# A change to a kernel

A Trainium2 kernel in raw Bass. Each change is traced through the code before it is run; then its result is given, and at the end why.

## The inputs

From the reference program:

~~~python
D_MODEL = 1024
BATCH = 1
SEQ = 4096
DEPTH = 1
CHUNK = 64
N_MIXERS = 4
HEAD_DIM = 64
W_MIX = D_MODEL
N_HEADS = W_MIX // HEAD_DIM
N_KV_HEADS = 4
KV_W = N_KV_HEADS * HEAD_DIM
SWA_WINDOW = 128
SWA_PREV_CHUNKS = SWA_WINDOW // CHUNK - 1
CHUNK_PREV = 8
REL_CLIP = 128
CONV_WIDTH = 3
N_MEM = 256
MEM_HEADS = 4
MEM_HEAD_DIM = 128
MEM_W = MEM_HEADS * MEM_HEAD_DIM
BRANCH_W = W_MIX + MEM_W
DECAY_LORA = 64
ICLR_LORA = 64
RWKV_HEADS = N_HEADS
RWKV_HEAD_DIM = HEAD_DIM
GN_EPS = 64e-5
NORM_EPS = 1e-6
NEG_INF = -1e30
P_A = 3 * W_MIX
P_B = W_MIX + 2 * KV_W
P_C = 3 * W_MIX
P_D = 3 * W_MIX + DECAY_LORA + ICLR_LORA
P_MIX = (P_A, P_B, P_C, P_D)
kernel_name = 'interleaved_chunk_causal_hybrid_trunk'
_drawn_inputs = setup_inputs
def setup_inputs(seed: int = 0) -> dict:
    key = jax.random.key(seed)
    ks = jax.random.split(key, 26)
    f32 = jnp.float32
    def nrm(k, shape, scale):
        return jax.random.normal(k, shape, f32) * scale
    n_a, n_b, n_c, n_d = _n_of(0), _n_of(1), _n_of(2), _n_of(3)
    extra = BRANCH_W + MEM_W
    return {
        'x': nrm(ks[0], (BATCH, SEQ, D_MODEL), 1.0),
        'mem': nrm(ks[1], (BATCH, N_MEM, D_MODEL), 1.0),
        'pre_norm': 1.0 + nrm(ks[2], (DEPTH, D_MODEL), 0.1),
        'post_norm': 1.0 + nrm(ks[3], (DEPTH, D_MODEL), 0.1),
        'mem_norm': 1.0 + nrm(ks[4], (DEPTH, D_MODEL), 0.1),
        'w_mem_kv': nrm(ks[5], (DEPTH, D_MODEL, 2 * MEM_W), D_MODEL ** -0.5),
        'w_out': nrm(ks[6], (DEPTH, BRANCH_W, D_MODEL), BRANCH_W ** -0.5),
        'w_in_a': nrm(ks[7], (n_a, D_MODEL, P_A + extra), D_MODEL ** -0.5),
        'conv_a': nrm(ks[8], (n_a, CONV_WIDTH, W_MIX), CONV_WIDTH ** -0.5),
        'w_in_b': nrm(ks[9], (n_b, D_MODEL, P_B + extra), D_MODEL ** -0.5),
        'sinks_b': nrm(ks[10], (n_b, N_HEADS), 1.0),
        'w_in_c': nrm(ks[11], (n_c, D_MODEL, P_C + extra), D_MODEL ** -0.5),
        'relbias_c': nrm(ks[12], (n_c, N_HEADS, 2 * REL_CLIP + 1), 0.5),
        'w_in_d': nrm(ks[13], (n_d, D_MODEL, P_D + extra), D_MODEL ** -0.5),
        'mu_d': jax.random.uniform(ks[14], (n_d, P_D), f32, 0.0, 1.0),
        'w0_d': jax.random.uniform(ks[15], (n_d, W_MIX), f32, -2.0, 4.0),
        'w2_d': nrm(ks[16], (n_d, DECAY_LORA, W_MIX), DECAY_LORA ** -0.5),
        'a0_d': nrm(ks[17], (n_d, W_MIX), 0.5),
        'a2_d': nrm(ks[18], (n_d, ICLR_LORA, W_MIX), ICLR_LORA ** -0.5),
        'kk_d': 0.85 + nrm(ks[19], (n_d, W_MIX), 0.1),
        'ka_d': 1.0 + nrm(ks[20], (n_d, W_MIX), 0.1),
        'rk_d': nrm(ks[21], (n_d, W_MIX), 0.1),
        'lnw_d': 1.0 + nrm(ks[22], (n_d, W_MIX), 0.1),
        'lnb_d': nrm(ks[23], (n_d, W_MIX), 0.02),
    }
def setup_inputs(seed=0):
    import zlib
    import numpy as np
    out = dict(_drawn_inputs(seed))
    spreads = {}
    factors = {'mem_norm': 7.083}
    for name, (base, spread) in spreads.items():
        noise = np.random.default_rng([zlib.crc32(name.encode()), seed]).standard_normal(out[name].shape)
        drawn = base * np.exp(spread * noise) if base else spread * noise
        out[name] = __import__('jax').numpy.asarray(drawn.astype(out[name].dtype))
    for name, factor in factors.items():
        out[name] = (out[name] * factor).astype(out[name].dtype)
    return out
~~~

## The kernel

This version passes the check below. Parts that the changes do not touch are left out, as marked.

~~~python
from contextlib import ExitStack
import concourse.bass as bass
from concourse import mybir
P = 128
D = 1024
SEQ = 4096
T = 512
NT = SEQ // T
SUB = T // P
KT = D // P
HK = KT // 2
CONV = 3
HALO = CONV - 1
MH = 4
HD = 128
NM = 256
MT = NM // P
BR = D + MH * HD
BT = BR // P
HALF = 512
EPS = 1e-6
SCALE = HD ** -0.5
MACROS = NT // 2
PAIRS = 20
PRODUCTS = 7
ALL_PAIRS = MACROS * PAIRS
STEPS = PAIRS * PRODUCTS
DIRECT = 2
UNITS0 = (PAIRS - DIRECT) * PRODUCTS
KINDS = ["m", "m"] + ["c", "u", "b", "g"] * 4 + ["q", "q"]
FIRST_C, FIRST_Q = 2, 18
LAST_ROWS = list(range(18, PAIRS)) + list(range(18))
SECOND_ROWS = list(range(DIRECT, 18)) + list(range(DIRECT)) + list(range(18, PAIRS))
LATE = [PAIRS + SECOND_ROWS.index(n) for n in range(DIRECT)]
LATE_RAW_AT = 96
WARM = (26, 14)
R1, R5, R6, R3, R7, R2, R4, M0, M1 = range(PRODUCTS + 2)
SLOTS = 4
CHUNKS = 6
UNIT = 2 * HALF
X_AFTER = {2: 0, 3: 2, 4: 1, 5: 3}
OUT = MACROS
OUT_PAIRS = NT * SUB // 2
LAST_PAIR = ALL_PAIRS + OUT_PAIRS - 1
FIRST_ORDER = [R1, R5, R6, R3, R7, R2, R4, M0, M1]
OUT_ORDER = [R1, R5, R6, R3, M0, R7, R2, M1, R4]
OUT_STEPS = [(ALL_PAIRS + j, r) for j in range(OUT_PAIRS) for r in (OUT_ORDER if j else FIRST_ORDER)]
OUT_X_AT = {122: R1, 123: R5, 124: R6, 125: R3}
SUMS_MACRO = MACROS - 2
# ... lines 50 to 55 stand in the diff
SCORE_AT = [34 + 79 * n // (HEADS - 1) for n in range(HEADS)]
TURN_AT = [s + 3 for s in SCORE_AT]
WEIGH_AT = [s + 4 for s in SCORE_AT]
ORDER = [(p, r) for p in range(DIRECT, ALL_PAIRS) for r in range(PRODUCTS)]
UNIT_OF = {}
KV_UNIT = {}
for _p, _r in ORDER:
    UNIT_OF[_p, _r] = len(UNIT_OF) + len(KV_UNIT)
    _s = (_p - (MACROS - 1) * PAIRS) * PRODUCTS + _r
    if _s in KV_AT:
        for _h in range(2):
            KV_UNIT[KV_AT.index(_s), _h] = len(UNIT_OF) + len(KV_UNIT)
FIRST_OUT = len(UNIT_OF) + len(KV_UNIT)
for _p, _r in OUT_STEPS:
    UNIT_OF[_p, _r] = len(UNIT_OF) + len(KV_UNIT)
ALL_UNITS = len(UNIT_OF) + len(KV_UNIT)
BUILT = {u: n for n, u in enumerate(sorted([u for (p, r), u in UNIT_OF.items() if p < PAIRS or p in LATE or p >= ALL_PAIRS]
                                           + list(KV_UNIT.values())))}
LOADS = {}
for _u in range(ALL_UNITS):
    if _u not in BUILT:
        LOADS[_u] = sum(1 for v in LOADS if v % SLOTS == _u % SLOTS) + 1
KEPT = {u for (p, r), u in UNIT_OF.items() if p < PAIRS or p in LATE}
def kept_to(u):
    return sum(v in KEPT for v in range(u % SLOTS, u + 1, SLOTS))
X11, X21, X22, X12, G0, G1 = range(6)
FIRST_UNITS = [(p, x) for x in (X11, X21, X12, X22) for p in range(DIRECT)]
FIRST_PLACES = [0, 1, 3, 4, 2, 5, 6, 7]
FIRST = FIRST_UNITS + [(p, x) for half in ((X11, X21), (X12, X22)) for p in range(DIRECT) for x in half]
PLACE, TIMES, WAS = {}, {}, {}
for _i, _p in enumerate(list(range(PAIRS)) + LATE + list(range(ALL_PAIRS, ALL_PAIRS + OUT_PAIRS))):
    for _x in (X11, X21, X22, X12) if _p < ALL_PAIRS else (X11, X21, X22, X12, G0, G1):
        if _p < DIRECT:
            _n = FIRST_PLACES[FIRST_UNITS.index((_p, _x))]
        elif _p < ALL_PAIRS:
            _n = (0, 1, 3, 4, 2, 5)[(4 * (_i - DIRECT) + _x) % CHUNKS]
        elif _x in (X22, G0, G1):
            _n = (2, 4, 5)[((X22, G0, G1).index(_x) + _p) % 3]
        else:
            _n = {X11: 0, X21: 1, X12: 3}[_x]
        _before = [k for k in PLACE if PLACE[k] == _n]
        PLACE[_p, _x], TIMES[_p, _x] = _n, len(_before) + 1
        if _before:
            WAS[_p, _x] = _before[-1]
def row_of(p):
    return {1: SECOND_ROWS, MACROS - 1: LAST_ROWS}.get(p // PAIRS, range(PAIRS))[p % PAIRS]
# ... lines 102 to 105 left out
def built_pair(p):
    if p < PAIRS:
        return p - DIRECT
    return PAIRS - DIRECT + (LATE.index(p) if p in LATE else DIRECT + p - ALL_PAIRS)
# ... lines 110 to 113 left out
def hop_count(m, r):
    return (R2, M0, R3, R5, R6, R7, R4).index(r) + 1 if m == 0 else m * PRODUCTS + r + 1
def trunk(nc, x, x_t, mem, mem_x, in_gains, post_g, conv, w_in, w_kv, w_conv, w_mem, out):
# ... lines 117 to 121 left out
    with ExitStack() as ctx:
# ... lines 123 to 170 left out
        mem_in = at("mem_in", X_AT, [KT, NM])
        mem_hi = at("mem_hi", X_AT + 8 * KB, [KT, NM], f32r)
        mem_lo = at("mem_lo", X_AT + 16 * KB, [KT, NM], f32r)
        raw_kv = [raws[:, 0:2, :], raws[:, 2:4, :]]
        out_sums = raws[:, 0:4, :]
        k_hi = at("k_hi", X_AT, [MH, NM], f32r)
        k_lo = at("k_lo", X_AT + 4 * KB, [MH, NM], f32r)
        probs = at("probs", X_AT + 8 * KB, [2, SUB, NM])
# ... lines 179 to 198 left out
        rs_kept = nc.dram_tensor("rs_kept", [NT + 1, T], f32, kind="Internal").ap()
        spread_rs = [psum[:, 4, :], psum[:, 5, :]]
        kv_out = psum[:, 5, 0:NM]
# ... lines 202 to 208 left out
        mem_kept = nc.dram_tensor("mem_kept", [NT * SUB, P, MH, P], f32, kind="Internal").ap()
        q_kept = nc.dram_tensor("q_kept", [MACROS, MH, 2, P, T], f32, kind="Internal").ap()
        m_kept = nc.dram_tensor("m_kept", [MACROS, MH, 2, P, T], f32, kind="Internal").ap()
        sums_kept = nc.dram_tensor("sums_kept", [4, P, HK, HALF], f32, kind="Internal").ap()
        g_kept = nc.dram_tensor("g_kept", [NT * SUB, 2, P, HK, P], f32, kind="Internal").ap()
# ... lines 214 to 317 left out
        def raw_used(eng, p, x):
            if p < DIRECT:
                eng.wait_ge(first_unit_lo, FIRST_UNITS.index((p, x)) + 1)
# ... lines 321 to 330 left out
        def mix_free(eng, p):
            if p == ALL_PAIRS:
                eng.wait_ge(g_kept_dma, 32 * 4 * MACROS)
# ... lines 334 to 341 left out
            return hop_hi[:, slot, x, :], hop_lo[:, slot, x, :]
        def first_output(n):
            p, x = FIRST[(4 if n < 4 else 8) + n]
            f, t = int(x == X22), n // 4
            return p, f, t, psum[:, (6 + f if p == 0 else 4 + f) if t else p + 2 * f, :]
        TEMP = {R3: u2[:], R7: p5[:], R2: s1[:]}
        def temp(p, r):
            return TEMP[r]
        def silu_count(p, r):
            if p < DIRECT:
                return (6, 8)[p]
            return 4 * count("mg", p) + ORDER_OF[r]
        OF = {R3: 1, R7: 3, R2: 0, R4: 2}
        ORDER_OF = {R3: 1, R7: 2, R2: 3, R4: 4}
        def temp_free(eng, p, r):
            kind = kind_of(p)
            if kind in "qcy":
                eng.wait_ge({R3: c12_done, R7: c22_done, R2: c11_done}[r], seven_to(p))
            elif kind == "m":
                eng.wait_ge(silu_done, silu_count(p, r))
            else:
                eng.wait_ge({"u": z_done, "b": b_used, "g": gated}[kind], 4 * conv_group(p) + ORDER_OF[r])
        def sums_before(p, r):
            return 4 * built_pair(p) + min(r, 4)
        def conv_group(p):
            return (p // PAIRS) * 4 + (row_of(p) - FIRST_C) // 4
        def zb_free(eng, p):
            m = p // PAIRS
            if kind_of(p) == "q":
                if row_of(p) > FIRST_Q:
                    eng.wait_ge(q_kept_dma, 16 * (2 * m + 1))
                elif m < MACROS - 1:
                    eng.wait_ge(tap0_done, 4 * 4 * (m + 1))
                    eng.wait_ge(halo_out, 2 * 4 * (m + 1))
                else:
                    eng.wait_ge(q_kept_dma, 16 * 2 * m)
            elif row_of(p) > FIRST_C:
                eng.wait_ge(tap0_done, 4 * conv_group(p))
                eng.wait_ge(halo_out, 2 * conv_group(p))
            elif m:
                eng.wait_ge(q_kept_dma, 16 * count("q", p))
            else:
                eng.wait_ge(m_kept_dma, 16 * 2)
# ... lines 385 to 391 stand in the diff
            if tile == NT:
                return mem_x.rearrange("(p c) d -> p c d", c=NM // P)[:, c, :]
            return x[tile * T:(tile + 1) * T, :].rearrange("(p c) d -> p c d", c=SUB)[:, c, :]
        @block.sync
        def _(sp):
            def load_raw(p, x):
                if (p, x) in WAS:
                    raw_used(sp, *WAS[p, x])
                if p < ALL_PAIRS:
                    src = w_in[row_of(p), x]
                else:
                    sub = 2 * (p - ALL_PAIRS) + (x in (X21, X22, G1))
                    if x in (G0, G1):
                        for h in range(2):
                            sp.wait_ge(mem_kept_dma[h], 16 * MH // 2 * (sub // SUB + 1))
                        src = flat(mem_kept[sub])
                    else:
                        sp.wait_ge(g_kept_dma, 32 * 4 * (sub // (2 * SUB) + 1))
                        src = flat(g_kept[sub, 1 * (x in (X22, X12))])
                sp.dma_start(raw(p, x), src).then_inc(raw_dma[PLACE[p, x]], 16)
            def load_x(n, m):
                tile, half = n % 2, n // 2
                sp.dma_start(x_in[:, tile, half * HK:(half + 1) * HK, :],
                             x_t[2 * m + tile][:, half * HK:(half + 1) * HK, :]).then_inc(x_dma[n], 16)
            def load_out(r):
                src = {R1: w_conv[0, :, 0:HK, :], R2: w_conv[0, :, HK:, :], R3: w_conv[1, :, HK:, :],
                       R7: sums_kept[0], R4: sums_kept[1], R5: sums_kept[2], R6: sums_kept[3]}[r]
                sp.dma_start(OUT_OF[r], src).then_inc(x_dma[OUT_LOAD[r][0]], 16)
            def load_unit(p, r):
                u = UNIT_OF[p, r]
                slot = u % SLOTS
                sp.wait_ge(unit_done, u - SLOTS + 1)
                if u - SLOTS in KEPT:
                    sp.wait_ge(slot_kept[slot], 16 * kept_to(u - SLOTS))
                sp.dma_start(flat(slots[:, slot, :, :].bitcast(f32)),
                             w_split[row_of(p) * PRODUCTS + r]).then_inc(slot_dma[slot], 16)
            def keep_unit(p, r):
                u = UNIT_OF[p, r]
                slot = u % SLOTS
                sp.wait_ge(w_lo, BUILT[u] + 1)
                sp.dma_start(w_split[row_of(p) * PRODUCTS + r],
                             flat(slots[:, slot, :, :].bitcast(f32))).then_inc(slot_kept[slot], 16)
            def load_first_rows(tile):
# ... lines 435 to 481 left out
            for m in range(1, MACROS):
                for i in range(PAIRS):
                    p = m * PAIRS + i
                    for r in range(PRODUCTS):
# ... lines 486 to 499 left out
                        if m + 1 < MACROS:
# ... lines 501 to 510 left out
                        if now in KV_AT and KV_AT.index(now) + 2 < KV_BLOCKS:
                            load_kv(KV_AT.index(now) + 2)
# ... lines 513 to 531 left out
                            for x in (X11, X21, X22, X12, G0, G1):
                                load_raw(ALL_PAIRS, x)
                    if i in X_AFTER and m + 1 < MACROS:
                        sp.wait_ge(hop_lo_done, (m + 1) * PRODUCTS)
                        load_x(X_AFTER[i], m + 1)
            sp.wait_ge(hop_lo_done, OUT * PRODUCTS + R6 + 1)
            load_out(R4)
            sp.wait_ge(tap0_done, 4 * 4 * MACROS)
            sp.wait_ge(halo_out, 2 * 4 * MACROS)
            sp.dma_start(w_raw[:], w_mem[0]).then_inc(w_mem_dma[0], 16)
            sp.wait_ge(hop_lo_done, OUT * PRODUCTS + R3 + 1)
            sp.dma_start(Y22, w_mem[1]).then_inc(w_mem_dma[1], 16)
            for p in range(ALL_PAIRS + 1, LAST_PAIR + 1):
                for x in (X11, X21, X22, X12, G0, G1):
                    load_raw(p, x)
            n = NT * SUB - 1
            for half in range(2):
                part = slice(half * HALF, (half + 1) * HALF)
                sp.wait_ge(y_final, n + half + 1)
                sp.dma_start(out[n * P:(n + 1) * P, part], x_res[n % XP][:, part]).then_inc(out_last, 16)
            sp.wait_ge(out_last, 32)
        @block.gpsimd
        def _(pool):
            pool.dma_start(gains[:], in_gains).then_inc(small_dma, 16)
            pool.dma_start(conv_w[:], conv).then_inc(small_dma, 16)
            pool.memset(ones[:], 1.0).then_inc(consts_set, 1)
            pool.memset(eps[:], EPS).then_inc(consts_set, 1)
            pool.memset(z_halo[:], 0.0).then_inc(consts_set, 1)
            pool.memset(ident[:], 0.0).then_inc(consts_set, 1)
            pool.wait_ge(consts_set, 4)
            pool.affine_select(out=ident[:], in_=ident[:], compare_op=ALU.not_equal, fill=1.0, base=0,
                               pattern=[[-1, P]], channel_multiplier=1).then_inc(consts_set, 1)
            def load_row(tile, c):
                if tile == 2 and c == 0:
                    pool.wait_ge(first_unit_lo, len(FIRST_UNITS))
                pool.wait_ge(squared, SUB * tile + c)
                pool.dma_start(row[:], rows_of(tile, c)).then_inc(row_dma, 16)
            def spread_wide(tile, n=T):
                pool.wait_ge(rs_done, tile + 1)
                pool.dma_start(rs_kept[tile, 0:n].rearrange("(p c) -> p c", p=P), tok_rs[:, tile % 2, 0:n // P]).then_inc(rs_out_dma, 16)
                pool.wait_ge(rs_out_dma, 16 * (tile - 1))
                pool.wait_ge(normed, KT * tile)
                pool.dma_start(rs_wide[:, 0:n], rs_kept[tile, 0:n].partition_broadcast(P)).then_inc(rs_wide_dma, 16)
# ... lines 575 to 589 stand in the diff
                m, i, kind = p // PAIRS, row_of(p), kind_of(p)
                if kind == "q":
                    pool.wait_ge(c12_done, seven_to(p))
                    pool.wait_ge(c22_done, seven_to(p))
                    pool.wait_ge(c11_done, seven_to(p))
                    pool.wait_ge(copied, count("qcy", p) + 1)
                    pool.dma_start(kept_as(q_kept, m, i - FIRST_Q), zb[:, :, HALO:]).then_inc(q_kept_dma, 16)
                if kind == "m":
                    pool.wait_ge(silu_done, silu_count(p, R4))
                    pool.dma_start(kept_as(m_kept, m, i), zb[:, :, HALO:] if p == 1 else mix[:]).then_inc(m_kept_dma, 16)
                if kind == "g":
                    group = (i - FIRST_C) // 4
                    pool.wait_ge(gated, 4 * (count("g", p) + 1))
                    for f in range(2):
                        pool.dma_start(g_kept[2 * SUB * m:2 * SUB * (m + 1), group // 2, :, group % 2 * 2 + f, :].rearrange("s p n -> p s n"),
                                       flat(mix[:, 2 * f:2 * f + 2, :]).rearrange("p (s n) -> p s n", n=P)).then_inc(g_kept_dma, 16)
            def keep_gated(n):
                t, h = divmod(n, MH)
                pool.wait_ge(mem_gated, n + 1)
                pool.dma_start(mem_kept[t * SUB:(t + 1) * SUB, :, h, :].rearrange("s p n -> p s n"),
                               gated_mem[:, n % 2, :].rearrange("p (s n) -> p s n", n=P)).then_inc(mem_kept_dma[n % 2], 16)
            def out_sums_in(k):
                if k:
                    pool.wait_ge(sums_kept_dma, 16 * k)
                for tile in range(2):
                    pool.dma_start(out_sums[:, 2 * tile:2 * tile + 2, :], w_conv[tile, :, k:KT:HK, :]).then_inc(out_raw_dma, 16)
            def out_sums_out(k):
                pool.wait_ge(out_sum_done, 4 * (k + 1))
                pool.dma_start(sums_kept[:, :, k, :].rearrange("s p n -> p s n"), out_sums).then_inc(sums_kept_dma, 16)
            for p in range((MACROS - 1) * PAIRS):
                m, i = divmod(p, PAIRS)
                for step in range(PRODUCTS * i, PRODUCTS * (i + 1)):
                    rows(m, step)
                keep(p)
                if m == SUMS_MACRO and i in SUMS_AFTER:
                    k = SUMS_AFTER.index(i)
                    if k == 0:
                        pool.wait_ge(w_lo, BUILT[UNIT_OF[LATE[-1], R4]] + 1)
                    if k:
                        out_sums_out(k - 1)
                    if k < HK:
# ... lines 631 to 640 stand in the diff
                    if step == WEIGH_AT[n] + 1:
                        keep_gated(n)
            keep(ALL_PAIRS - 1)
            def load_residual(n):
                if n >= XP:
                    pool.wait_ge(out_dma[n % XP], 16 * (n // XP))
                pool.dma_start(x_res[n % XP], x[n * P:(n + 1) * P, :]).then_inc(x_res_dma[n % XP], 16)
            for h in range(2):
                pool.wait_ge(mem_kept_dma[h], 16 * HEADS // 2)
            pool.dma_start(post_gain[:], post_g).then_inc(post_dma, 16)
            pool.wait_ge(w_mem_lo, 1)
            load_residual(0)
            load_residual(1)
            for n in range(NT * SUB - 1):
                if n + 2 < NT * SUB:
                    load_residual(n + 2)
                pool.wait_ge(y_final, n + 1)
                pool.dma_start(out[n * P:(n + 1) * P, :], x_res[n % XP]).then_inc(out_dma[n % XP], 16)
            for n in range(XP):
                pool.wait_ge(out_dma[n], 16 * len(range(n, NT * SUB - 1, XP)))
        @block.scalar
        def _(act):
            def square(tile, c):
                if tile < 2:
                    src = first_rows[:, tile, c, :]
                    act.wait_ge(first_row_dma[tile][c], 16)
                else:
                    src = row[:]
                    act.wait_ge(row_dma, 16 * (SUB * (tile - 2) + c + 1))
                    act.wait_ge(sd_done, tile - 1)
                nc.scalar.activation(src, src, ACT.Square, accum_out=tok_sq[:, tile % 2, c:c + 1]).then_inc(squared, 1)
            def root(tile, n=T):
                act.wait_ge(squared, SUB * tile + n // P)
                if tile >= 2:
                    act.wait_ge(rs_done, tile - 1)
                nc.scalar.activation(tok_sd[:, tile % 2, 0:n // P], tok_sq[:, tile % 2, 0:n // P], ACT.Sqrt,
                                     scale=1.0 / D, bias=eps[:]).then_inc(sd_done, 1)
            def build_hi(u, src):
                slot = u % SLOTS
                if u >= SLOTS:
                    act.wait_ge(unit_done, u - SLOTS + 1)
                    if u - SLOTS in KEPT:
                        act.wait_ge(slot_kept[slot], 16 * kept_to(u - SLOTS))
# ... lines 684 to 690 left out
            def ahead(m, step):
# ... lines 692 to 694 left out
                elif m == MACROS - 1 and n >= STEPS:
# ... lines 696 to 751 left out
                            act.wait_ge(g_kept_dma, 32 * count("g", p))
                    if r == R4:
                        if kind == "g" and conv_group(p):
                            act.wait_ge(gated, 4 * conv_group(p))
                        dst, src = (st[:] if kind == "g" else mix[:, OF[r], :]), a
                    else:
                        act.wait_ge({R3: c12_done, R7: c22_done, R2: c11_done}[r], seven_to(p))
                        src = temp(p, r)
                        dst = src if kind == "g" else mix[:, OF[r], :]
                    nc.scalar.activation(dst, src, ACT.Silu).then_inc(silu_done, 1)
            def keys_values(b):
                act.wait_ge(unit_done, KV_UNIT[b, 1] + 1)
                if b < MH:
                    nc.scalar.activation(k_hi[:, b, :], kv_out, ACT.Copy).then_inc(kv_hi_done, 1)
                elif b == KV_BLOCKS - 1:
                    nc.scalar.activation(flat(v_hi[:]), flat(v_out), ACT.Copy).then_inc(kv_hi_done, 1)
            def query(n):
                act.wait_ge(q_dma[n % 2], 16 * (n // 2 + 1))
                if n:
                    act.wait_ge(scores_done, n)
                nc.scalar.activation(q_hi[:], q_raw[n % 2], ACT.Copy).then_inc(q_hi_done, 1)
            def soften(n):
                act.wait_ge(nmax_done, n + 1)
                if n >= 2:
                    act.wait_ge(turned_done, n - 1)
                for s in range(SUB):
                    nc.scalar.activation(probs[:, n % 2, s, :], scores[:, s, :], ACT.Exp, scale=SCALE, bias=nmax[:, s:s + 1],
                                         accum_out=rsum[:, s:s + 1]).then_inc(exp_done, 1)
            def turned(n):
                act.wait_ge(turned_done, n + 1)
                if n:
                    act.wait_ge(pv_done, n)
                for a in range(MT):
                    nc.scalar.activation(pt_hi[:, a, :], probs_t[:, a, :], ACT.Copy).then_inc(pt_hi_done, 1)
            def attention(step):
                if step == SCORE_AT[0] - 1:
                    query(0)
                for n in range(HEADS):
                    if step == TURN_AT[n] + 1:
                        turned(n)
                for n in range(HEADS):
                    if step == SCORE_AT[n] + 1:
                        if n + 1 < HEADS:
# ... lines 795 to 802 stand in the diff
                if step + 1 in KV_AT:
                    for half in range(2):
                        kv_hi(KV_AT.index(step + 1), half)
            def first_units_hi(x):
                for p in range(DIRECT):
                    raw_landed(act, p, x)
                    nc.scalar.activation(first_unit(p, x)[0], raw(p, x), ACT.Copy).then_inc(first_unit_hi, 1)
            def first_outputs(n):
                p, f, t, bank = first_output(n)
                act.wait_ge(first_done, (5 if n < 4 else 9) + n)
                dst = mix[:, 2 * f + t, :] if p == 0 else zb[:, 2 * f + t, HALO:]
                nc.scalar.activation(dst, bank, ACT.Silu).then_inc(silu_done, 1)
            act.wait_ge(consts_set, 5)
            nc.scalar.activation(ysd[:, 0:1], eps[:], ACT.Sqrt)
            for c in range(SUB):
                square(0, c)
            root(0)
            first_units_hi(X11)
            for half in range(2):
                two = slice(2 * half, 2 * half + 2)
                act.wait_ge(normed, 2 * half + 2)
                nc.scalar.activation(hop_hi[:, R1, two, :], Y11[:, two, :], ACT.Copy).then_inc(first_hop_hi, 1)
            first_units_hi(X21)
            for c in range(SUB):
                square(1, c)
            root(1)
            first_units_hi(X12)
            operand_hi(0, R2)
            first_units_hi(X22)
            act.wait_ge(normed, normed_for(0, "12"))
            nc.scalar.activation(hop_hi[:, R6, :, :], Y12, ACT.Copy).then_inc(hop_hi_done, 1)
            operand_hi(0, R3)
            for n in range(4):
                first_outputs(n)
            operand_hi(0, R5)
            unit_hi(DIRECT, R1)
            unit_hi(DIRECT, R5)
            operand_hi(0, R6)
            unit_hi(DIRECT, R6)
            unit_hi(DIRECT, R3)
            first_outputs(4)
            first_outputs(5)
            operand_hi(0, R7)
            first_outputs(6)
            first_outputs(7)
            operand_hi(0, R4)
            for p in range(DIRECT, ALL_PAIRS):
                m, i = divmod(p, PAIRS)
                for r in range(PRODUCTS):
                    step = i * PRODUCTS + r
# ... lines 853 to 860 stand in the diff
                    if i == PAIRS - 1 and m + 1 < OUT and r in (R1, R5, R3, R7, R4):
                        operand_hi(m + 1, {R1: R1, R5: R5, R3: R6, R7: R3, R4: R7}[r])
                    if i == PAIRS - 1 and m + 1 == OUT and r != R4:
                        operand_hi(OUT, r)
                    if m and step == R1:
                        operand_hi(m, R2)
                    if m and step == R6:
                        operand_hi(m, R4)
# ... lines 869 to 878 stand in the diff
                p = ALL_PAIRS + n // 2
                if n == 0:
                    act.wait_ge(mem_gated, HEADS)
                if n % 2 == 0:
                    act.wait_ge(c12_done, seven_to(p))
                    act.wait_ge(c11_done, seven_to(p))
                else:
                    act.wait_ge(copied, count("qcy", p) + 1)
                    act.wait_ge(c22_full, p - ALL_PAIRS + 1)
                if n >= 2:
                    act.wait_ge(ysd_done, n - 1)
                nc.scalar.activation(flat(junk), flat(mix[:, n % 2 * 2:n % 2 * 2 + 2, :]), ACT.Square,
                                     accum_out=ysq[:, n % 2, 0:1]).then_inc(ysq_done, 1)
                act.wait_ge(ysq_done, n + 1)
                if n >= 2:
                    act.wait_ge(yrs_done, n - 1)
                nc.scalar.activation(ysd[:, n % 2:n % 2 + 1], ysq[:, n % 2, 0:1], ACT.Sqrt, scale=1.0 / D,
                                     bias=eps[:]).then_inc(ysd_done, 1)
            for n, (p, r) in enumerate(OUT_STEPS):
                if r == R1 and p > ALL_PAIRS:
                    norm_root(2 * (p - ALL_PAIRS) - 1)
                if r == M1:
                    norm_root(2 * (p - ALL_PAIRS))
                if r in (R1, R5, R6):
                    evacuate(p, r)
                if UNIT_OF[p, r] == done_with(p, R4) and p < LAST_PAIR:
                    evacuate(p, R4)
                ahead(OUT, n)
                if n == 0:
                    operand_hi(OUT, R4)
                if n == 2:
                    act.wait_ge(w_mem_dma[0], 16)
                    act.wait_ge(hop_lo_done, OUT * PRODUCTS + R7 + 1)
                    nc.scalar.activation(WM_HI[0], w_raw[:], ACT.Copy).then_inc(w_mem_hi, 1)
                if n == 3:
                    act.wait_ge(w_mem_dma[1], 16)
                    act.wait_ge(hop_lo_done, OUT * PRODUCTS + R2 + 1)
                    nc.scalar.activation(WM_HI[1], Y22, ACT.Copy).then_inc(w_mem_hi, 1)
            act.wait_ge(c22_full, OUT_PAIRS)
            act.wait_ge(ysd_done, NT * SUB - 2)
            nc.scalar.activation(junk[:, 0, :], mix[:, 3, :], ACT.Square, accum_out=ysq[:, 1, 0:1]).then_inc(ysq_done, 1)
            act.wait_ge(unit_done, ALL_UNITS)
            nc.scalar.activation(junk[:, 1, :], bank_a[LAST_PAIR % 2], ACT.Square,
                                 accum_out=ysq[:, 1, 1:2]).then_inc(ysq_done, 1)
            act.wait_ge(ysq_done, NT * SUB + 1)
            act.wait_ge(bias_done, 1)
            act.wait_ge(yrs_done, NT * SUB - 2)
            nc.scalar.activation(ysd[:, 1:2], ysq[:, 1, 1:2], ACT.Sqrt, scale=1.0 / D, bias=y_bias[:]).then_inc(ysd_done, 1)
        @block.vector
        def _(dve):
            def inverse(tile, n=T):
                dve.wait_ge(sd_done, tile + 1)
                if tile >= 4:
                    dve.wait_ge(rs_out_dma, 16 * (tile - 3))
                rs = tok_rs[:, tile % 2, :]
                nc.vector.reciprocal(rs[:, 0:n // P], tok_sd[:, tile % 2, 0:n // P]).then_inc(rs_done, 1)
                if tile >= 2:
                    return
                dve.wait_ge(rs_done, tile + 1)
                for c in range(n // P):
                    nc.vector.tensor_scalar(diag_of(tile)[:, c * P:(c + 1) * P], ident[:], rs[:, c:c + 1], None,
                                            ALU.mult).then_inc(diag_done, 1)
# ... lines 941 to 1005 left out
            def ahead(m, step):
# ... lines 1007 to 1009 left out
                elif m == MACROS - 1 and n >= STEPS:
# ... lines 1011 to 1144 left out
            def memory(p, r, step):
                if 13 <= step < 15:
                    dve.wait_ge(rs_wide_dma, 16 * (NT - 1))
                    dve.wait_ge(mem_dma, 16)
                    for k in range(HK * (step - 13), HK * (step - 13) + HK):
                        y = mem_in[:, k, :]
                        nc.vector.scalar_tensor_tensor(out=y, in0=y, scalar=gains[:, 1, k:k + 1], in1=rs_wide[:, 0:NM],
# ... lines 1152 to 1156 left out
                if step + 1 in KV_AT:
                    for half in range(2):
                        kv_lo(KV_AT.index(step + 1), half)
            dve.wait_ge(small_dma, 32)
            dve.wait_ge(consts_set, 5)
            def first_units_lo(x):
                for p in range(DIRECT):
                    hi, lo = first_unit(p, x)
                    dve.wait_ge(first_unit_hi, FIRST_UNITS.index((p, x)) + 1)
                    nc.vector.tensor_tensor(lo, raw(p, x), hi.bitcast(f32), ALU.subtract).then_inc(first_unit_lo, 1)
            inverse(0)
            first_units_lo(X11)
            for k in range(HK):
                if k == 0:
                    dve.wait_ge(x_dma[0], 16)
                norm(0, k)
            for half in range(2):
                two = slice(2 * half, 2 * half + 2)
                dve.wait_ge(first_hop_hi, half + 1)
                nc.vector.tensor_tensor(hop_lo[:, R1, two, :], Y11[:, two, :], hop_hi[:, R1, two, :].bitcast(f32),
                                        ALU.subtract).then_inc(first_hop_lo, 1)
            first_units_lo(X21)
            dve.wait_ge(x_dma[2], 16)
            for k in range(HK, KT):
                norm(0, k)
            inverse(1)
            first_units_lo(X12)
            operand_lo(0, R2)
            first_units_lo(X22)
            dve.wait_ge(x_dma[1], 16)
            dve.wait_ge(x_dma[3], 16)
            for k in range(KT):
                norm(1, k)
            dve.wait_ge(hop_hi_done, hop_count(0, M0))
            nc.vector.tensor_tensor(hop_lo[:, R6, :, :], Y12, hop_hi[:, R6, :, :].bitcast(f32),
                                    ALU.subtract).then_inc(hop_lo_done, 1)
            operand_lo(0, R3)
            token_sum(0, 0)
            build(DIRECT, R1)
            operand_lo(0, R5)
            token_sum(0, 1)
            build(DIRECT, R5)
            token_sum(0, 2)
            operand_lo(0, R6)
            build(DIRECT, R6)
            build(DIRECT, R3)
            token_sum(0, 3)
            operand_lo(0, R7)
            operand_lo(0, R4)
            for p in range(DIRECT, ALL_PAIRS):
                m, i = divmod(p, PAIRS)
                kind = kind_of(p)
                for r in range(PRODUCTS):
                    step = i * PRODUCTS + r
# ... lines 1211 to 1218 stand in the diff
                    if r == R1 and p and kind_of(p - 1) == "g":
                        use(p - 1, R4)
                    if kind in "ub":
                        if r in (R3, R7, R2, R4):
                            use(p, r)
                    if kind == "g" and r in (R7, R2, R4):
                        use(p, {R7: R3, R2: R7, R4: R2}[r])
                    if kind == "u" and r == R4:
                        convolve(p, 0)
                    if kind == "b" and r in (R1, R5, R6):
                        convolve(p, r - R1 + 1)
                    ahead(m, step)
                    if m == SUMS_MACRO:
                        for k, first in enumerate(SUMS_AT):
                            if first <= step < first + 4:
                                out_sum(k, step - first)
                    if i == PAIRS - 1 and m + 1 == OUT and r in (R5, R6, R3, R2, R4):
                        operand_lo(OUT, {R5: R1, R6: R5, R3: R6, R2: R3, R4: R7}[r])
                    if i == PAIRS - 1 and m + 1 < OUT:
                        if r in (R5, R6, R7, R2):
                            operand_lo(m + 1, {R5: R1, R6: R5, R7: R6, R2: R3}[r])
                        if r in (R6, R7):
                            token_sum(m + 1, {R6: 1, R7: 2}[r])
                    if m and step == R1:
                        operand_lo(m, R7)
                    if m and step == R5:
                        operand_lo(m, R2)
                        token_sum(m, 3)
                    if m and step == R3:
                        operand_lo(m, R4)
                    if m + 1 < MACROS:
                        for half, (squares, roots, norms) in enumerate(prefetch_steps(m)):
                            tile = 2 * (m + 1) + half
                            if step == roots + 1:
                                inverse(tile)
                            if 0 <= step - norms < KT:
# ... lines 1255 to 1260 stand in the diff
                one = slice(n % 2, n % 2 + 1)
                y, row = flat(mix[:, n % 2 * 2:n % 2 * 2 + 2, :]), x_res[n % XP]
                dve.wait_ge(ysd_done, n + 1)
                nc.vector.reciprocal(yrs[:, one], ysd[:, one]).then_inc(yrs_done, 1)
                dve.wait_ge(yrs_done, n + 1)
                if n == 0:
                    dve.wait_ge(post_dma, 16)
                nc.vector.scalar_tensor_tensor(out=y, in0=y, scalar=yrs[:, one], in1=post_gain[:],
                                               op0=ALU.mult, op1=ALU.mult).then_inc(y_scaled, 1)
                dve.wait_ge(x_res_dma[n % XP], 16 * (n // XP + 1))
                dve.wait_ge(y_scaled, n + 1)
                nc.vector.tensor_tensor(row, y, row, ALU.add).then_inc(y_final, 1)
            for n, (p, r) in enumerate(OUT_STEPS):
                j = p - ALL_PAIRS
                if n == 0:
                    use(ALL_PAIRS - 1, R4)
                if n and OUT_STEPS[n - 1][1] == M1 and p < LAST_PAIR:
                    finish(2 * (OUT_STEPS[n - 1][0] - ALL_PAIRS))
                if (p, r) == (LAST_PAIR, M1):
                    add(p, R2)
                    finish(2 * (p - ALL_PAIRS))
                if r == R5 and j:
                    finish(2 * j - 1)
                for output in (R3, R7, R2):
                    if UNIT_OF[p, r] == done_with(p, output) and (p, output) != (LAST_PAIR, R2):
                        add(p, output)
                if r == M1:
                    dve.wait_ge(unit_done, UNIT_OF[p, M1] + 1)
                    dve.wait_ge(c22_done, seven_to(p))
                    nc.vector.tensor_tensor(mix[:, 3, :], bank_m[p % 2], mix[:, 3, :], ALU.add).then_inc(c22_full, 1)
                if n < 2:
                    operand_lo(OUT, (R2, R4)[n])
                ahead(OUT, n)
                if n in (3, 4):
                    half = n - 3
                    dve.wait_ge(w_mem_hi, half + 1)
                    dve.wait_ge(hop_lo_done, (OUT + 1) * PRODUCTS)
                    nc.vector.tensor_tensor(WM_LO[half], (w_raw[:], Y22)[half], WM_HI[half].bitcast(f32),
                                            ALU.subtract).then_inc(w_mem_lo, 1)
            n, row = NT * SUB - 1, x_res[(NT * SUB - 1) % XP]
            dve.wait_ge(c22_full, OUT_PAIRS)
            dve.wait_ge(ysq_done, n + 1)
            nc.vector.tensor_scalar(y_bias[:], ysq[:, 1, 0:1], 1.0 / D, EPS, ALU.mult, ALU.add).then_inc(bias_done, 1)
# ... lines 1304 to 1316 left out
        def _(pe):
# ... lines 1318 to 1467 left out
            for p in range(DIRECT, ALL_PAIRS):
                m, i = divmod(p, PAIRS)
                for r in range(PRODUCTS):
                    step = i * PRODUCTS + r
                    multiply(p, r)
                    if m + 1 == MACROS:
                        if step in KV_AT:
                            keys_values(KV_AT.index(step))
# ... lines 1476 to 1488 left out
def kernel(**inputs):
# ... lines 1490 to 1505 left out
    ins = {
        "x": np.asarray(inputs["x"])[0],
        "x_t": np.asarray(inputs["x"])[0].reshape(NT, T, KT, P).transpose(0, 3, 2, 1),
        "mem": np.asarray(inputs["mem"])[0].reshape(NM, KT, P).transpose(2, 1, 0),
# ... lines 1510 to 1528 left out
~~~

## The check

Each version is built for the chip and then run in the instruction-level simulator with its race detector on. The run must end, and the outputs must be finite and agree with the reference within bounds. A version can fail by a data race, a semaphore race, a deadlock, NaN or inf, wrong values, a read of memory that it has not written, or a refusal by the build. The simulator fills memory that was never written with NaN and refuses most reads of bytes that still belong to an earlier tile.

## Change 1, to the kernel above

~~~diff
--- before.py
+++ after.py
@@ -50,6 +50,7 @@
 SUMS_AFTER = list(range(6, 6 + 2 * HK + 1, 2))
 SUMS_AT = [PRODUCTS * i + 13 for i in SUMS_AFTER[:HK]]
 OUT_RAW_AT = 127
+MEM_SQUARES = (108, 118)
 KV_BLOCKS = 2 * MH
 KV_AT = [18 + 2 * b for b in range(KV_BLOCKS)]
 HEADS = NT * MH
@@ -385,7 +386,7 @@
         def normed_for(m, block):
             return 2 * KT * m + ("11", "21", "12", "22").index(block) * HK + HK
         def prefetch_steps(m):
-            return (41, 52, 63), (69, 80, 91)
+            return ((20, 27, 34, 41), 43, 63), ((54, 60, 66, 72), 74, 91)
         def rows_of(tile, c):
             if tile < 2:
                 return x[tile * T + c * P:tile * T + (c + 1) * P, :]
@@ -575,15 +576,18 @@
             def rows(m, step):
                 for half, (squares, roots, norms) in enumerate(prefetch_steps(m)):
                     tile = 2 * (m + 1) + half
-                    if step == squares - 11:
+                    if step == squares[0] - 6:
                         load_row(tile, 0)
                     for c in range(1, SUB):
-                        if step == squares + 3 * c - 2:
+                        if step == squares[c - 1] + 1:
                             load_row(tile, c)
                     if step == roots + 2:
                         spread_wide(tile)
-                if m == MACROS - 2 and step == 100:
-                    load_row(NT, 0)
+                if m == MACROS - 2:
+                    if step in (MEM_SQUARES[0] - 6, MEM_SQUARES[0] + 1):
+                        load_row(NT, int(step > MEM_SQUARES[0]))
+                    if step == MEM_SQUARES[1] + 3:
+                        spread_wide(NT, NM)
             def kept_as(kept, m, f):
                 return kept[m, 2 * f:2 * f + 2].rearrange("f t p n -> p (f t) n")
             def keep(p):
@@ -631,10 +635,6 @@
                         out_sums_in(k)
             for step in range(PAIRS * PRODUCTS):
                 p, r = divmod(step, PRODUCTS)
-                if step == 2:
-                    load_row(NT, 1)
-                if step == 7:
-                    spread_wide(NT, NM)
                 if r == R5 and p:
                     keep((MACROS - 1) * PAIRS + p - 1)
                 for n in range(HEADS):
@@ -795,8 +795,6 @@
                             query(n + 1)
                         soften(n)
             def memory(p, r, step):
-                if step in (1, 4):
-                    square(NT, step // 4)
                 if step == 15:
                     act.wait_ge(normed, NT * KT + KT)
                     nc.scalar.activation(mem_hi[:], mem_in[:], ACT.Copy).then_inc(mem_hi_done, 1)
@@ -853,8 +851,6 @@
                     if m + 1 == MACROS:
                         if step - 1 in KV_AT:
                             keys_values(KV_AT.index(step - 1))
-                        if step == 5:
-                            root(NT, NM)
                         attention(step)
                     evacuate(p, r)
                     ahead(m, step)
@@ -869,10 +865,15 @@
                     if m + 1 < MACROS:
                         for half, (squares, roots, norms) in enumerate(prefetch_steps(m)):
                             tile = 2 * (m + 1) + half
-                            if step in range(squares, squares + 3 * SUB, 3):
-                                square(tile, (step - squares) // 3)
+                            if step in squares:
+                                square(tile, squares.index(step))
                             if step == roots:
                                 root(tile)
+                        if m == MACROS - 2:
+                            if step in MEM_SQUARES:
+                                square(NT, MEM_SQUARES.index(step))
+                            if step == MEM_SQUARES[1] + 1:
+                                root(NT, NM)
                     else:
                         memory(p, r, step)
             def norm_root(n):
@@ -1211,8 +1212,6 @@
                     if m + 1 == MACROS:
                         if step - 1 in KV_AT:
                             keys_values(KV_AT.index(step - 1))
-                        if step == 6:
-                            inverse(NT, NM)
                         attention(step)
                     if r in (R3, R7, R2):
                         add(p, r)
@@ -1255,6 +1254,8 @@
                                 norm(tile, step - norms)
                         if step == 99:
                             token_sum(m + 1, 0)
+                        if m == MACROS - 2 and step == MEM_SQUARES[1] + 2:
+                            inverse(NT, NM)
                     if m + 1 == MACROS:
                         memory(p, r, step)
             def finish(n):
~~~

### Trace

1. The diff in order.
- Constants: adds `MEM_SQUARES = (108, 118)`.
- `prefetch_steps`: the squares become a tuple of four steps, (20,27,34,41) and (54,60,66,72). The roots move from 52 and 80 to 43 and 74. The norms stay at 63 and 91.
- `rows` (Pool): row loads at `squares[0] - 6` and `squares[c - 1] + 1`. In macro 2 the memory row load at 100 moves to 102, and it gains the one at 109 and `spread_wide(NT, NM)` at 121. This touches `row`, `row_dma`, `tok_rs`, `rs_kept[8]`, `rs_wide`, `rs_out_dma` and `rs_wide_dma`.
- Pool, last macro: `load_row(NT, 1)` and `spread_wide(NT, NM)` are removed.
- Scalar: the squares and root of tile NT leave `memory` and step 5 and go to macro 2, steps 108, 118 and 119.
- Vector: `inverse(NT, NM)` moves from step 6 of macro 3 to step 120 of macro 2.

2. Users of the new tuple. Scalar now tests `step in squares` and calls `square(tile, squares.index(step))`, giving c = 0..3. Pool indexes `squares[0]` and `squares[c - 1]`. Vector uses only `roots` and `norms`. Every printed user fits the tuple; a user in the omitted lines cannot be seen.

3. Row counts. `load_row` waits `squared >= 4*tile + c`, and `square` waits `row_dma >= 16*(4*(tile-2)+c+1)`.
- First trip, tile 2 c 0: load at step 14 waits 8, which the eight squares of tiles 0 and 1 meet. Square at 20 waits 16.
- Middle trip, tile 5 c 2: load at 61 waits 22, square at 66 waits 16*15 = 240, and 4*3+2 rows came before it.
- Last, tile 8: loads at 102 and 109 give `int(step > 108)` = 0 and 1, waiting 32 and 33. Squares at 108 and 118 wait 400 and 416, after 24 earlier rows.
One load is outstanding at a time, because each waits for the square of its predecessor. Neither an overwritten `row` nor an ambiguous DMA count remains.

4. Is the earlier first load unsafe, if `row` shares bytes with the first raw units? The line `if tile == 2 and c == 0: pool.wait_ge(first_unit_lo, len(FIRST_UNITS))` still runs. Also, in macro 0 the old Pool queue between steps 14 and 30 held only `keep(2)` and `keep(3)`, rows "c" and "u", which have no branch in `keep` and so no wait. The old load stood behind the same waits, so the move opens nothing there.

5. Statistics slots. `square(8, c)` writes `tok_sq[:, 0, c]` after `sd_done >= 7`, meaning the root of tile 6 has read that slot. `root(8, 256)` waits `squared >= 34`, exactly 32 + 2, and `rs_done >= 7`, the reciprocal of tile 6 that read `tok_sd` slot 0. `inverse(8, 256)` waits `sd_done >= 9` and `rs_out_dma >= 80`; spreads cover tiles 2..6 for that value, so the old content of `tok_rs` slot 0 has left. The Trainium skill warns that same-engine order does not make a read after write safe; the `squared` wait in `root` covers the Scalar pair.

6. `rs_wide`, now overwritten in macro 2. `spread_wide(8, 256)` waits `rs_done >= 9`, writes `rs_kept[8, 0:256]`, waits `rs_out_dma >= 112` (the seventh spread), then `normed >= 64`. Eight tiles times eight norms make 64, and the last norm is macro 2 step 98. So no norm still reads the old scale. The reader in `memory` waits `rs_wide_dma >= 16*(NT-1)` = 112, met by seven spreads, tiles 2..8. `rs_kept` has nine rows and `rearrange` with p=128 gives c=2, matching `tok_rs[:, 0, 0:2]`. An alias of `rs_wide` between steps 98 and the old step 7 would be in omitted allocations; no printed line shows one.

7. Can the tile 6 and 7 spreads fall behind? Pool reaches `spread_wide(tile)` at 45 and 76. Vector does `inverse` at 44 and 75, after Scalar's roots at 43 and 74. The norms at 63 and 91 follow. Tile 7's spread waits `normed >= 56`, met by the norms of tile 6 at steps 63..70. For tile 3 in macro 0 the value is 24, met likewise. No cycle appears.

8. Could Pool's `keep` block a row that Scalar needs? Pool's step S follows the keeps of earlier pairs.
- Macro 2, c 0 of tile 6: load at 14 follows `keep(41)`, kind "m", which waits the `Silu` of pair 41's R4. Scalar stops for the row only at step 20, six steps into the next pair.
- Macro 1, c 2: load at 28 follows the keep of pair index 3, a "g" under `SECOND_ROWS`, which waits `gated`. Vector's last gate is `use(p - 1, R4)` at R1 of the next pair, step 28, while Scalar stops at 34. The Silu behind that gate must already be issued around step 28.
- Macro 0 or 2: load at 35 follows `keep` of row 4, no wait, and the spread at 45 follows the "g" keep whose gate is step 42.
The exact lag of `done_with` is omitted, but Vector's use at R1 bounds the "g" case.

9. The summing blocks in macro 2 also sit on Pool. `SUMS_AFTER` = 6,8,10,12,14 and `SUMS_AT` = 55,69,83,97.
- After pair 8, Pool waits for Vector steps 55..58. Loads at 55 and 61 precede this block, and the load at 67 follows it for the square at 72. Vector through 58 does not need the square at 72.
- After pair 10, Pool waits for steps 69..72; the spread at 76 was already issued in pair 10.
- After pair 12 it waits for 83..86, ahead of the load at 102.
- After pair 14 it waits for 97..100, ahead of the load at 109 for the square at 118.
The new memory trips are therefore fed: 102 before 108, 109 before 118, then root 119, reciprocal 120, spread 121. Each waits on an earlier step of another engine, so the chain closes without a loop.

10. Removed blocks. The old calls carried their waits inside `load_row`, `square`, `root`, `inverse` and `spread_wide`, and every one still runs once. No printed later wait depends on their place in macro 3. Vector's `memory` at 13 keeps both `rs_wide_dma` and `mem_dma`. No new buffer or operand kind appears, so space and legality are unchanged.

11. Weighing. Most exposed is the write of `rs_wide` by the early `spread_wide(NT, NM)`, closed by `pool.wait_ge(normed, KT * tile)` with 64. Next is Pool blocking between keeps and rows, which the step order closes as far as printed lines show. The forecast is that the version passes, with leftover doubt on omitted aliases and lags.

Verdict before the run: it passes the check (chance of passing: 89 in 100).

### Result

The version passed the check. It also gave the right result on a Trainium2 chip.

## Why change 1 passed

A near version deadlocked:

~~~text
DeadlockException: Deadlock detected!
simulate(): machine quiescent with 7 timeline(s) still parked — deadlock:
  Core 0: DVE waits for an instruction of its own.
  Core 0: DVE is stuck at I-6306 (TensorTensor, kernel.py:965): normed (Sem157) is 16 and must be >= 28. DVE I-7721 (TensorScalarPtr, kernel.py:1152) would add 1, but comes 865 instructions after this wait, on the same engine; 7 more instructions would add to it.
  Core 0: ACT is stuck at I-3005 (EventSemaphore, just before kernel.py:684): w_sum (Sem132) is 52 and must be >= 53. DVE I-6317 (TensorTensor, kernel.py:997) would add 1, but comes 6 instructions after I-6306, where DVE is stuck; 91 more instructions would add to it.
[cut]
~~~

From that version to this one:

~~~diff
--- before.py
+++ after.py
@@ -1251,10 +1251,10 @@
                             if step == roots + 1:
                                 inverse(tile)
-                        if m == MACROS - 2 and step == MEM_SQUARES[1] + 2:
-                            inverse(NT, NM)
                             if 0 <= step - norms < KT:
                                 norm(tile, step - norms)
                         if step == 99:
                             token_sum(m + 1, 0)
+                        if m == MACROS - 2 and step == MEM_SQUARES[1] + 2:
+                            inverse(NT, NM)
                     if m + 1 == MACROS:
                         memory(p, r, step)
~~~

The easiest place to break is Vector's prefetch block, where the moved `inverse(NT, NM)` joins a body that also holds the norms. The guard `if 0 <= step - norms < KT:` must stay directly in `for half, ...`, running at steps 63 to 70 and 91 to 98 of macros 0 to 2. The passing version keeps it there and puts `if m == MACROS - 2 and step == MEM_SQUARES[1] + 2:` after `token_sum`, outside that loop.

In the near version the new `if` took the norm guard into its own body. That body stands after the loop, where `norms` keeps 91 from the last pass, so at step 120 `step - norms` is 29, not below `KT` = 8, and none of the 48 prefetch norms runs.

The message fits. `normed` is 16, the startup norms of tiles 0 and 1. The wanted 28 equals `normed_for(1, "12")`, 16 + 8 + 4; the wait is likely in `token_sum` for macro 1. The one listed later adder, I-7721 with seven more, makes eight, likely the norms in `memory`, behind the stuck instruction on the same engine. ACT's `w_sum` wait follows from that.

The rule comes from the code and the message: a wait on a count that only its own engine raises needs those increments issued ahead of it on that in-order queue.

The trace in hindsight. The forecast was right. Steps 6 and 7 come nearest to the deciding point: they count 64 norms, with the last at step 98 and tile 6's at 63 to 70. Those counts hold only because the norm guard stays in the `half` loop. The trace did not examine that nesting, nor that the moved `inverse` stands outside the loop and so runs once.

The pass settles, for the simulator, step 6's doubt about a `rs_wide` alias in left-out allocations and step 8's doubt about the lag of `done_with`. Both rested on omitted lines. The right result on the chip agrees but does not show every schedule safe.

To carry over. When a change adds a conditional among the lines of a loop of prefetch steps, check which following lines fall into its body, and recount the increments that each later wait on the same engine needs.
